# A change to a kernel

A Trainium2 kernel in Tile. Each change is traced through the code before it is run; then its result is given, and at the end why.

## The inputs

From the reference program:

~~~python
D_MODEL = 2048
BATCH = 1
SEQ = 256
DEPTH = 2
GRID_W = 64
MIX_WIDTH = D_MODEL
HALF = MIX_WIDTH // 2
HEAD_DIM = 128
NA_HEADS = HALF // HEAD_DIM
NA_WIN_ROWS_MAX = 8
NA_WIN_COLS = 16
HG_HEADS = HALF // HEAD_DIM
HG_EXPAND = 128
HG_FDIM = HG_HEADS * HG_EXPAND
HG_VDIM = HALF // HG_HEADS
HG_CHUNK = 64
POOL_WINDOWS = (2, 4, 8, 16)
POOL_GROUPS = len(POOL_WINDOWS)
POOL_GROUP_DIM = HALF // POOL_GROUPS
GQA_Q_HEADS = HALF // HEAD_DIM
GQA_KV_HEADS = 2
KV_W = GQA_KV_HEADS * HEAD_DIM
Q_BLOCK = 128
ROPE_THETA = 10000.0
FFN_HIDDEN = -(-8 * D_MODEL // (3 * 256)) * 256
AB_IN = 3 * HALF + 2 * HG_FDIM + HG_FDIM + 2 * HALF
CD_IN = HALF + HALF + 2 * KV_W
N_AB = (DEPTH + 1) // 2
N_CD = DEPTH // 2
DN_ALPHA = (2 * DEPTH) ** 0.25
DN_BETA = (8 * DEPTH) ** -0.25
LN_EPS = 1e-5
RMS_EPS = 1e-6
kernel_name = "hybrid_natten_hgrn2_pool_gqa_encoder"
_drawn_inputs = setup_inputs
def setup_inputs(seed: int = 0) -> dict:
    key = jax.random.key(seed)
    ks = jax.random.split(key, 19)
    n = jax.random.normal
    f32 = jnp.float32
    return {
        "x": n(ks[0], (BATCH, SEQ, D_MODEL), f32),
        "ab_w_in": n(ks[1], (N_AB, D_MODEL, AB_IN), f32) * D_MODEL ** -0.5,
        "ab_w_out": n(ks[2], (N_AB, MIX_WIDTH, D_MODEL), f32) * (MIX_WIDTH ** -0.5 * DN_BETA),
        "na_rpb": 0.1 * n(ks[3], (N_AB, NA_HEADS, 2 * NA_WIN_ROWS_MAX - 1, 2 * NA_WIN_COLS - 1), f32),
        "hg_lb_logits": 0.5 * n(ks[4], (N_AB, HG_FDIM), f32),
        "hg_norm_w": 1.0 + 0.1 * n(ks[5], (N_AB, HALF), f32),
        "cd_w_in": n(ks[6], (N_CD, D_MODEL, CD_IN), f32) * D_MODEL ** -0.5,
        "cd_w_out": n(ks[7], (N_CD, MIX_WIDTH, D_MODEL), f32) * (MIX_WIDTH ** -0.5 * DN_BETA),
        "pool_w": n(ks[8], (N_CD, POOL_GROUPS, POOL_GROUP_DIM, POOL_GROUP_DIM), f32) * POOL_GROUP_DIM ** -0.5,
        "pool_scale": 1.0 + 0.1 * n(ks[9], (N_CD, HALF), f32),
        "d_q_norm": 1.0 + 0.1 * n(ks[10], (N_CD, HEAD_DIM), f32),
        "d_k_norm": 1.0 + 0.1 * n(ks[11], (N_CD, HEAD_DIM), f32),
        "ln_mix_g": 1.0 + 0.1 * n(ks[12], (DEPTH, D_MODEL), f32),
        "ln_mix_b": 0.02 * n(ks[13], (DEPTH, D_MODEL), f32),
        "ffn_w_gate": n(ks[14], (DEPTH, D_MODEL, FFN_HIDDEN), f32) * D_MODEL ** -0.5,
        "ffn_w_up": n(ks[15], (DEPTH, D_MODEL, FFN_HIDDEN), f32) * D_MODEL ** -0.5,
        "ffn_w_down": n(ks[16], (DEPTH, FFN_HIDDEN, D_MODEL), f32) * (FFN_HIDDEN ** -0.5 * DN_BETA),
        "ln_ffn_g": 1.0 + 0.1 * n(ks[17], (DEPTH, D_MODEL), f32),
        "ln_ffn_b": 0.02 * n(ks[18], (DEPTH, D_MODEL), f32),
    }
def setup_inputs(seed=0):
    import zlib
    import numpy as np
    out = dict(_drawn_inputs(seed))
    spreads = {}
    factors = {'na_rpb': 8.0, 'hg_norm_w': 3.546, 'd_q_norm': 8.0, 'd_k_norm': 8.0, 'pool_scale': 2.727}
    for name, (base, spread) in spreads.items():
        noise = np.random.default_rng([zlib.crc32(name.encode()), seed]).standard_normal(out[name].shape)
        drawn = base * np.exp(spread * noise) if base else spread * noise
        out[name] = __import__('jax').numpy.asarray(drawn.astype(out[name].dtype))
    for name, factor in factors.items():
        out[name] = (out[name] * factor).astype(out[name].dtype)
    return out
~~~

## The kernel

This version passes the check below. Parts that the changes do not touch are left out, as marked.

~~~python
import math
from contextlib import ExitStack
import numpy as np
import concourse.bass as bass
import concourse.tile as tile
from concourse import mybir
from concourse._compat import with_exitstack
from concourse.masks import make_identity
F32 = mybir.dt.float32
F32R = mybir.dt.float32r
I32 = mybir.dt.int32
AF = mybir.ActivationFunctionType
ALU = mybir.AluOpType
PSUM = bass.MemoryType.PSUM
P = 128
T = 256
NT = T // P
D = 2048
KT = D // P
NCH = 512
HEADS = 8
HID = 5632
NHC = HID // NCH
GRID_W = 64
NA_COLS = 16
POOL_WINDOWS = (2, 4, 8, 16)
EDGE = max(POOL_WINDOWS) // 2
LEVELS = (1, 2, 4, 8, 16, 32, 64)
ALPHA = 4.0 ** 0.25
LN_EPS = 1e-5
RMS_EPS = 1e-6
QSCALE = 128 ** -0.5
FILL = -3.0e38
A_Q, A_K, A_V, H_Q, H_FF, H_FB, H_I, H_G = (8 * i for i in range(8))
def ab_plan():
    def chunk(kind, i):
        if kind in ("g", "v"):
            return [(H_G if kind == "g" else A_V) + 4 * i + a for a in range(4)]
        first, second = {"hgz": (H_FF, H_FB), "hgq": (H_Q, H_I), "qk": (A_Q, A_K)}[kind]
        return [first + 2 * i, first + 2 * i + 1, second + 2 * i, second + 2 * i + 1]
    return [((kind, i), chunk(kind, i)) for kind, i in AB_ORDER]
def cd_plan():
    return [
        ("kv", list(range(16, 20))),
        (("q", 0), list(range(8, 12))),
        (("c", 0), list(range(0, 4))),
        (("q", 1), list(range(12, 16))),
        (("c", 1), list(range(4, 8))),
    ]
AB_ORDER = (('hgz', 0), ('hgq', 0), ('hgz', 1), ('hgq', 1), ('g', 0), ('v', 0), ('qk', 0), ('qk', 1), ('hgz', 2), ('hgq', 2), ('hgz', 3), ('hgq', 3), ('v', 1), ('qk', 2), ('qk', 3), ('g', 1))
AB_OUT_GROUPS = (2, 0, 1, 3)
CD_OUT_GROUPS = (2, 0, 1, 3)
FIRST_STEP = 5
HELD = 6
FREE = 7
PHASES = ((0, 1, 2), (3, 4, 5, 6), (7, 8, 9, 10))
@with_exitstack
def trunk(ctx: ExitStack, tc: tile.TileContext, a, out):
    nc = tc.nc
    mult, add, sub = ALU.mult, ALU.add, ALU.subtract
    cp = ctx.enter_context(tc.tile_pool(name="cp", bufs=1))
    wp = ctx.enter_context(tc.tile_pool(name="wp", bufs=1))
    ap_ = ctx.enter_context(tc.tile_pool(name="acts", bufs=1))
    sm = ctx.enter_context(tc.tile_pool(name="sm", bufs=4))
    ps = ctx.enter_context(tc.tile_pool(name="ps", bufs=1, space=PSUM))
    mhalf = cp.tile([P, 32], F32, name="mhalf")[:, :8]
    nc.gpsimd.memset(mhalf, -0.5)
    ident = cp.tile([P, P], F32, name="ident")
    make_identity(nc, ident)
    def acc():
        return ps.tile([P, NCH], F32, tag="acc", name="acc", bufs=3)
    def trp():
        return ps.tile([P, NCH], F32, tag="tr", name="tr", bufs=2)
    def mxp():
        return ps.tile([P, NCH], F32, tag="mx", name="mx", bufs=3)
    def transpose(o, src, eye):
        return nc.tensor.transpose(o, src, eye)
    def split(hi, lo, src):
        nc.scalar.copy(hi, src)
        nc.vector.tensor_tensor(lo, src, hi.bitcast(F32), op=sub)
    pending = []
    rings = [(wp, 6)]
    turn = [0]
    def open_ring(pool, bufs):
        rings.append((pool, bufs))
        turn[0] = -12
    ahead = []
    held = [0]
    last_load = [None]
    first = [True]
    def load_half(src, between=()):
        behind = ahead if held[0] > 0 else ()
        held[0] -= 1
        slots = [r for r in rings for _ in range(r[1])]
        pool, bufs = rings[0] if turn[0] < 0 else slots[turn[0] * 3 % len(slots) if len(slots) % 3 else turn[0] % len(slots)]
        turn[0] += 1
        with tc.high_priority(offset=400):
            raw = wp.tile([P, 2, NCH], F32, tag="raw", name="raw", bufs=4)
            hi = pool.tile([P, 2, NCH], F32R, tag="whi", name="whi", bufs=bufs)
            lo = pool.tile([P, 2, NCH], F32R, tag="wlo", name="wlo", bufs=bufs)
            parts = 1 + len(between)
            n = 2 // parts
            for i in range(parts):
                if i:
                    between[i - 1]()
                s = slice(i * n, (i + 1) * n)
                load = nc.sync.dma_start(raw[:, s, :], src[:, s, :])
                if first[0]:
                    tc.keep_in_program_order(load)
                last_load[0] = load.ins
                with ExitStack() as order:
                    for ins in behind:
                        order.enter_context(tc.issue_after(ins))
                    split(hi[:, s, :], lo[:, s, :], raw[:, s, :])
        return hi, lo
    def mm_chunk(halves, lhs, outs, tok_major=False, after=None, before=None):
        n = len(halves)
        loaded = []
        def step():
            if next(pending[0], None) is None:
                pending.pop()
        def mms(i, tok, pin=False):
            hi, lo = loaded[i]
            k0 = halves[i][1]
            for kk in range(2):
                xh, xl = lhs(tok, k0 + kk)
                first = i == 0 and kk == 0
                last = i == n - 1 and kk == 1
                mm3(outs[tok], (xh, xl), (hi[:, kk, :], lo[:, kk, :]), first, last, pin)
        if tok_major:
            for i, (src, _) in enumerate(halves):
                if pending and i >= FREE:
                    held[0] = 1
                loaded.append(load_half(src))
            for tok in range(NT):
                for i in range(n):
                    if pending and i >= FIRST_STEP:
                        step()
                    mms(i, tok, True)
                    if pending and tok == 0:
                        held[0] = HELD
                while pending:
                    step()
                if after:
                    after(tok)
        else:
            for i, (src, _) in enumerate(halves):
                loaded.append(load_half(src, before(i) if before else ()))
                for tok in range(NT):
                    mms(i, tok)
            if after:
                for tok in range(NT):
                    after(tok)
    def rstd_of(var, n, scale=None, eps=LN_EPS):
        r = sm.tile([P, 8], F32, tag="rstd", name="rstd", bufs=6)
        if scale is None:
            nc.vector.tensor_scalar(r[:, :n], var, eps, None, op0=add)
        else:
            nc.vector.tensor_scalar(r[:, :n], var, scale, eps, op0=mult, op1=add)
        nc.gpsimd.tensor_tensor(r[:, :n], r[:, :n], mhalf[:, :n], op=ALU.pow)
        return r
    def new_xT():
        xh = [ap_.tile([P, KT, P], F32R, tag=f"xTh{t}", name=f"xTh{t}") for t in range(NT)]
        xl = [ap_.tile([P, KT, P], F32R, tag=f"xTl{t}", name=f"xTl{t}") for t in range(NT)]
        return xh, xl
    def new_yT():
        yh = ap_.tile([P, 4, T], F32R, tag="yTh", name="yTh", bufs=4)
        yl = ap_.tile([P, 4, T], F32R, tag="yTl", name="yTl", bufs=4)
        return yh, yl
    def x_lhs(xT):
        return lambda tok, k: (xT[0][tok][:, k, :], xT[1][tok][:, k, :])
    def y_lhs(groups):
        def f(tok, k):
            g = groups[k // 4]
            s = slice(tok * P, (tok + 1) * P)
            return g[0][:, k % 4, s], g[1][:, k % 4, s]
        return f
    def transpose4(src, hi, lo):
        t = trp()
        for k in range(4):
            transpose(t[:, k * P : (k + 1) * P], src[:, k * P : (k + 1) * P], ident)
        v = t.rearrange("p (k t) -> p k t", k=4)
        split(hi, lo, v)
    def split_tile(pool, shape, src, tag, bufs=1):
        hi = pool.tile(shape, F32R, tag=tag + "h", name=tag + "h", bufs=bufs)
        lo = pool.tile(shape, F32R, tag=tag + "l", name=tag + "l", bufs=bufs)
        if src is not None:
            split(hi, lo, src)
        return hi, lo
    def mm3(o, lhs, rhs, start, stop, pin=False):
        for n, (a, b) in enumerate(((1, 0), (0, 0), (0, 1))):
            ins = nc.tensor.matmul(o, lhs[a], rhs[b], start=start and n == 0, stop=stop and n == 2)
            if pin:
                tc.keep_in_program_order(ins)
    def at(pair, *ix):
        return pair[0][ix], pair[1][ix]
    def residual_tools(res, gam, bet, betT):
        stats = [sm.tile([P, 4, 6], F32, tag=f"st{t}", name=f"st{t}", bufs=1) for t in range(NT)]
        def evac(tok, n, psum, start, last):
            r = res[tok][:, n * NCH : (n + 1) * NCH]
            if start:
                nc.vector.scalar_tensor_tensor(r, r, ALPHA, psum, op0=mult, op1=add)
            else:
                nc.vector.tensor_tensor(r, r, psum, op=add)
            if last:
                nc.vector.bn_stats(stats[tok][:, n, :], r)
        def norm(tok, xT=None, out_rows=None):
            mv = sm.tile([P, 2], F32, tag="mv", name="mv", bufs=2)
            nc.vector.bn_aggr(mv, stats[tok])
            rstd = rstd_of(mv[:, 1:2], 1)
            def cols(j):
                s = slice(j * NCH, (j + 1) * NCH)
                return res[tok][:, s], gam[:, s], bet[:, s]
            def centre(j):
                r, g, _ = cols(j)
                return nc.vector.scalar_tensor_tensor(r, r, mv[:, 0:1], g, op0=sub, op1=mult)
            def scale(j):
                r, _, b = cols(j)
                return nc.vector.scalar_tensor_tensor(r, r, rstd[:, 0:1], b, op0=mult, op1=add)
            def store(j):
                nc.sync.dma_start(out_rows[tok * P : (tok + 1) * P, j * NCH : (j + 1) * NCH], cols(j)[0])
            if out_rows is None:
                for j in range(4):
                    dve = centre(j)
                for j in range(4):
                    r = cols(j)[0]
                    act = nc.scalar.activation(r, r, AF.Copy, scale=rstd[:, 0:1])
                ahead[:] = [dve.ins, act.ins]
                pending.append(flip(tok, xT))
            else:
                for j in (3, 0, 1):
                    tc.keep_in_program_order(centre(j))
                r, _, b = cols(3)
                nc.scalar.activation(r, r, AF.Copy, scale=rstd[:, 0:1])
                nc.gpsimd.tensor_tensor(r, r, b, op=add)
                for j in (0, 1, 2):
                    if j == 2:
                        tc.keep_in_program_order(centre(j))
                    tc.keep_in_program_order(scale(j))
                    store(j)
                store(3)
        def flip(tok, xT):
            for j in range(4):
                s = slice(j * NCH, (j + 1) * NCH)
                r = res[tok][:, s]
                with tc.high_priority(offset=1000):
# ... lines 247 to 249 left out
                    for part in range(2):
                        for k in range(4):
                            hi, lo = xT[0][tok][:, 4 * j + k, :], xT[1][tok][:, 4 * j + k, :]
                            tk, bk = t[:, k * P : (k + 1) * P], betT[:, 4 * j + k : 4 * j + k + 1]
                            if part == 0:
                                nc.scalar.activation(hi, tk, AF.Identity, bias=bk)
                            else:
                                nc.vector.scalar_tensor_tensor(lo, tk, bk, hi.bitcast(F32), op0=add, op1=sub)
                nc.gpsimd.tensor_tensor(r, r, bet[:, s], op=add)
                yield j
        return evac, norm
    def load_gb(pool, i, which):
        g = pool.tile([P, D], F32, tag="gam", name="gam", bufs=1)
        b = pool.tile([P, D], F32, tag="bet", name="bet", bufs=1)
        nc.sync.dma_start(g, a[f"ln_{which}_g"][i : i + 1, :].to_broadcast([P, D]))
        nc.sync.dma_start(b, a[f"ln_{which}_b"][i : i + 1, :].to_broadcast([P, D]))
        bT = pool.tile([P, 64], F32, tag="betT", name="betT", bufs=1)[:, :KT]
        nc.sync.dma_start(bT, a[f"ln_{which}_bT"][i])
        return g, b, bT
    def out_proj(w, order, groups, res, gb):
        evac, norm = residual_tools(res, *gb)
        lhs = y_lhs(groups)
        xT = new_xT()
        for n in range(4):
            outs = [acc() for _ in range(NT)]
            halves = [(w[n, 2 * g + i], 4 * g + 2 * i) for g in order for i in range(2)]
            def after(tok):
                with tc.high_priority(offset=1000 if n == 3 else 0):
                    evac(tok, n, outs[tok], True, True)
                    if n == 3:
                        norm(tok, xT)
            mm_chunk(halves, lhs, outs, tok_major=(n == 3), after=after)
        return xT
    def ffn(fp, layer, xT, res, gb, last):
        evac, norm = residual_tools(res, *gb)
        lhs = x_lhs(xT)
        new = None if last else new_xT
        nxt = [None]
        for pi, chunks in enumerate(PHASES):
            groups = {}
            for c in chunks:
                first = pi == 0 and c == 0
                gouts = [acc() for _ in range(NT)]
                sil = {}
                def silu(tok):
                    sil[tok] = fp.tile([P, NCH], F32, tag="sil", name="sil", bufs=3)
                    nc.scalar.activation(sil[tok], gouts[tok], AF.Silu)
                mm_chunk([(a[f"gate{layer}"][c, i], 2 * i) for i in range(8)], lhs, gouts, tok_major=first, after=silu)
                uouts = [acc() for _ in range(NT)]
                groups[c] = new_yT()
                def gated(tok):
                    nc.vector.tensor_tensor(sil[tok], sil[tok], uouts[tok], op=mult)
                    s = slice(tok * P, (tok + 1) * P)
                    transpose4(sil[tok], groups[c][0][:, :, s], groups[c][1][:, :, s])
                mm_chunk([(a[f"up{layer}"][c, i], 2 * i) for i in range(8)], lhs, uouts, after=gated)
            end = pi == len(PHASES) - 1
            if end and not last:
                nxt[0] = new_xT()
            gl = [groups[c] for c in chunks]
            for n in range(4):
                outs = [acc() for _ in range(NT)]
                halves = [(a[f"down{layer}"][n, 2 * c + i], 4 * ci + 2 * i) for ci, c in enumerate(chunks) for i in range(2)]
                def after(tok):
                    with tc.high_priority(offset=1000 if end and n == 3 else 0):
                        evac(tok, n, outs[tok], pi == 0, end)
                        if end and n == 3:
                            norm(tok, nxt[0], out if last else None)
                mm_chunk(halves, y_lhs(gl), outs, tok_major=(end and n == 3), after=after)
        return nxt[0]
    def attend(pool, probs, v_of):
        pts = []
        for p in probs:
            t = trp().rearrange("p (k q) -> p k q", k=NT)
            for kt in range(NT):
                for qt in range(NT):
                    transpose(t[:, kt, qt * P : (qt + 1) * P], p[:, qt, kt * P : (kt + 1) * P], ident)
            pts.append(split_tile(pool, [P, NT, T], t, "pt", 2))
        o = mxp().rearrange("p (h q) -> p h q", h=2)
        for h, pt in enumerate(pts):
            for kt in range(NT):
                mm3(o[:, h, :], v_of(h, kt), at(pt, slice(None), kt), kt == 0, kt == NT - 1)
        return o
    def exp_rows(pool, src, nm):
        e = pool.tile([P, NT, T], F32, tag="e", name="e", bufs=2)
        z = sm.tile([P, NT], F32, tag="z", name="z")
        for qt in range(NT):
            nc.scalar.activation(e[:, qt, :], src[:, qt, :], AF.Exp, bias=nm[:, qt : qt + 1], accum_out=z[:, qt : qt + 1])
        rz = sm.tile([P, NT], F32, tag="rz", name="rz")
        nc.vector.reciprocal(rz, z)
        for qt in range(NT):
            nc.vector.tensor_scalar(e[:, qt, :], e[:, qt, :], rz[:, qt : qt + 1], None, op0=mult)
        return e
    def ab_mixer(mp, xT, yT):
        def load_x(i):
            if i % 2:
                return ()
            x0 = mp.tile([P, NT, 4, P], F32, tag=("nat", "nat", "att", "obn")[i // 2], name="x0", bufs=2 - i // 4)
            s = slice(2 * i, 2 * i + 4)
            def part(tok):
                with tc.high_priority(offset=400):
                    tc.keep_in_program_order(nc.sync.dma_start(x0[:, tok], a["xT"][tok, :, s, :]))
                    split(xT[0][tok][:, s, :], xT[1][tok][:, s, :], x0[:, tok])
# ... lines 352 to 356 left out
        masks = mp.tile([P, len(LEVELS) + 1, P], I32, name="masks", bufs=1)
        colmask = mp.tile([P, GRID_W], F32, name="colmask", bufs=1)
        normw = mp.tile([P, HEADS * P], F32, name="normw", bufs=1)
        lg, ex, rs, lbp, lb, om = (sm.tile([P, HEADS], F32, name=n, bufs=1) for n in ("lg", "ex", "rs", "lbp", "lb", "om"))
        def constants_in():
            first[0] = False
            with tc.issue_after(last_load[0]):
                nc.sync.dma_start(lg, a["lb_logits"])
                nc.sync.dma_start(masks, a["level_masks"])
                nc.sync.dma_start(normw, a["hg_norm_w"][0:1, :].to_broadcast([P, HEADS * P]))
                nc.sync.dma_start(colmask, a["col_mask"])
            nc.vector.tensor_tensor(ex, lg, lg, op=sub)
            nc.scalar.activation(ex, ex, AF.Exp)
            nc.vector.reciprocal(rs, ex)
            nc.vector.tensor_tensor(lbp, ex, rs, op=mult)
            nc.vector.tensor_tensor(lb, lbp, lbp, op=sub)
            nc.vector.tensor_scalar(om, lb, -1.0, 1.0, op0=mult, op1=add)
        lhs = x_lhs(xT)
        obn, hg, vn = {}, {}, {}
        def pair(tag, bufs=2):
            return mp.tile([P, 2, T], F32, tag=tag, name=tag, bufs=bufs)
        def nat(outs, scale=None):
            t = mp.tile([P, NT, NCH], F32, tag="nat", name="nat", bufs=2)
            for tok in range(NT):
                if scale is None:
                    nc.scalar.copy(t[:, tok, :], outs[tok])
                else:
                    nc.scalar.activation(t[:, tok, :256], outs[tok][:, :256], AF.Copy, scale=scale)
                    nc.scalar.copy(t[:, tok, 256:], outs[tok][:, 256:])
            return t
        def pairT(t, col):
            q = trp().rearrange("p (h t) -> p h t", h=2)
            for h in range(2):
                for tok in range(NT):
                    transpose(
                        q[:, h, tok * P : (tok + 1) * P], t[:, tok, col + h * P : col + (h + 1) * P], ident
                    )
            return q
# ... lines 395 to 409 left out
        def hgq(i, outs):
            st = hg.pop(i)
            Pf, Pb, kf, kb = st["Pf"], st["Pb"], st["kf"], st["kb"]
            t = mp.tile([P, NT, 256], F32, tag="nat", name="natq", bufs=2)
            v = mp.tile([P, NT, 256], F32, tag="hv", name="hv", bufs=1)
# ... lines 415 to 425 left out
            att = mp.tile([P, 2, 4, P], F32, tag="att", name="att", bufs=1)
            def scores(kk, qq, cross):
                m = mxp().rearrange("p (g t) -> p g t", g=4)
                for h in range(2):
# ... lines 430 to 439 left out
            def mask(l):
                return masks[:, l : l + 1, :].to_broadcast([P, 4, P])
            for l, m in enumerate(LEVELS + (P,)):
                def cut(x, which):
                    return x.rearrange("p h (b w m) -> p (h b) w m", w=2, m=m)[:, :, which, :]
# ... lines 445 to 458 left out
                    def total(x, which, e):
                        return cut(x, which)[:, :, e : e + 1].to_broadcast([P, g, m])
# ... lines 461 to 478 left out
            ss = sm.tile([P, 4], F32, tag="ss", name="ss")
            j = mp.tile([P, P], F32, tag="junk", name="junk", bufs=1)
# ... lines 481 to 485 left out
            if i % 2 == 0:
                obn[i // 2] = mp.tile([P, NT, NCH], F32, tag="obn", name="obn", bufs=1)
# ... lines 488 to 501 left out
        def gate(j, outs):
            for tok in range(NT):
                sg = mp.tile([P, NCH], F32, tag="gsg", name="gsg", bufs=1)
                nc.scalar.activation(sg, outs[tok], AF.Sigmoid)
                nc.vector.tensor_tensor(sg, sg, outs[tok], op=mult)
                nc.vector.tensor_tensor(sg, sg, obn[j][:, tok, :], op=mult)
                s = slice(tok * P, (tok + 1) * P)
                transpose4(sg, yT[2 + j][0][:, :, s], yT[2 + j][1][:, :, s])
        def vals(j, outs):
            vn[j] = split_tile(mp, [P, NT, NCH], None, "av")
            for tok in range(NT):
                split(vn[j][0][:, tok, :], vn[j][1][:, tok, :], outs[tok])
        def natten(i, outs):
# ... lines 515 to 518 left out
            for h in range(2):
                bias = mp.tile([P, NT, T], F32, tag="bias", name="bias", bufs=2)
# ... lines 521 to 529 left out
            for h in range(2):
                bias = biases[h]
                s_ps = mxp().rearrange("p (q k) -> p q k", q=NT)
                for qt in range(NT):
                    q = at(qT, slice(None), h, slice(qt * P, (qt + 1) * P))
                    mm3(s_ps[:, qt, :], q, at(kT, slice(None), h), True, True)
                mx = sm.tile([P, NT], F32, tag="mx", name="mx")
                for qt in range(NT):
                    nc.vector.tensor_tensor_reduce(
# ... lines 539 to 542 left out
                        scalar=FILL,
                        op0=add,
                        op1=ALU.max,
                        accum_out=mx[:, qt : qt + 1],
                    )
                nm = sm.tile([P, NT], F32, tag="nm", name="nm")
                nc.vector.tensor_scalar(nm, mx, -1.0, None, op0=mult)
                probs.append(exp_rows(mp, bias, nm))
            col = [((2 * i + h) % 4) * P for h in range(2)]
            o = attend(mp, probs, lambda h, kt: at(vn[i // 2], slice(None), kt, slice(col[h], col[h] + P)))
            g, k0 = i // 2, 2 * (i % 2)
            split(yT[g][0][:, k0 : k0 + 2, :], yT[g][1][:, k0 : k0 + 2, :], o)
        do = {"hgz": hgz, "hgq": hgq, "g": gate, "v": vals, "qk": natten}
        for c, ((kind, i), _) in enumerate(ab_plan()):
            outs = [acc() for _ in range(NT)]
            mm_chunk([(a["ab_in"][c, n], 2 * n) for n in range(8)], lhs, outs, before=load_x if c == 0 else None)
            if c == 0:
                constants_in()
            do[kind](i, outs)
    def cd_mixer(mp, xT, yT):
        cc = mp.tile([P, NT, P], F32, name="cc", bufs=1)
        sn = mp.tile([P, NT, P], F32, name="sn", bufs=1)
        nc.sync.dma_start(cc, a["rope_cos"])
        nc.sync.dma_start(sn, a["rope_sin"])
        nw = {}
        for n in ("q", "k"):
            nw[n] = mp.tile([P, P], F32, name=f"nw{n}", bufs=1)
            nc.sync.dma_start(nw[n], a[f"d_{n}_norm"][0:1, :].to_broadcast([P, P]))
        nc.vector.tensor_scalar(nw["q"], nw["q"], QSCALE, None, op0=mult)
        pscale = mp.tile([P, 64], F32, name="pscale", bufs=1)[:, :8]
        nc.sync.dma_start(pscale, a["pool_scale"])
        rcount = mp.tile([P, 4, 2, EDGE], F32, name="rcount", bufs=1)
        nc.sync.dma_start(rcount, a["rcount"])
        band = mp.tile([P, 4, NT, T], F32R, name="band", bufs=1)
        for g in range(0, 4, 2):
            s = slice(g, g + 2)
            raw = wp.tile([P, 2, NT, T], F32, tag="raw", name="braw", bufs=4)
            nc.sync.dma_start(raw, a["band"][:, s])
            nc.scalar.copy(band[:, s], raw)
        lhs = x_lhs(xT)
        st = {}
        def normed(src, nh, w, tok):
            ss = sm.tile([P, 4], F32, tag="ss", name="ss")
            j = mp.tile([P, P], F32, tag="junk", name="junk", bufs=1)
# ... lines 587 to 589 left out
            x = mp.tile([P, 4, P], F32, tag="rx", name="rx", bufs=2)
            for h in range(nh):
                nc.vector.scalar_tensor_tensor(x[:, h, :], src[:, h, :], rstd[:, h : h + 1], w, op0=mult, op1=mult)
            y = mp.tile([P, 4, P], F32, tag="ry", name="ry", bufs=1)
# ... lines 594 to 606 left out
        def kv(outs):
            v = split_tile(mp, [P, NT, 256], None, "dv")
            t = trp().rearrange("p (h t) -> p h t", h=2)
            for tok in range(NT):
                split(v[0][:, tok, :], v[1][:, tok, :], outs[tok][:, 256:])
                x = normed(outs[tok][:, :256].rearrange("p (h d) -> p h d", d=P), 2, nw["k"], tok)
                for h in range(2):
                    transpose(t[:, h, tok * P : (tok + 1) * P], x[:, h, :], ident)
            st["v"], st["kT"] = v, split_tile(mp, [P, 2, T], t, "dkT")
        def q(j, outs):
# ... lines 617 to 624 left out
            for hp in range(2):
                probs = []
                for h in range(2):
# ... lines 628 to 631 left out
                    nm = sm.tile([P, NT], F32, tag="nm", name="nm")
# ... lines 633 to 636 left out
        def pool(j, outs):
            c = split_tile(mp, [P, NT, NCH], None, "cn")
            for tok in range(NT):
                split(c[0][:, tok, :], c[1][:, tok, :], outs[tok])
            for gg in range(2):
                g = 2 * j + gg
                pw = mp.tile([P, 2, T], F32, tag="pw", name="pw", bufs=2)
                nc.sync.dma_start(pw, a["pool_w"][:, g])
                pt_ps = mxp().rearrange("p (c t) -> p c t", c=2)
                for ct in range(2):
                    col = gg * 256 + ct * P
                    for tt in range(NT):
                        for e in (1, 0):
                            nc.tensor.matmul(
                                pt_ps[:, ct, :],
                                c[e][:, tt, col : col + P],
                                band[:, g, tt, :],
                                start=(tt == 0 and e == 1),
                                stop=(tt == NT - 1 and e == 0),
                            )
                pt = mp.tile([P, 2, T], F32, tag="ppt", name="ppt", bufs=1)
                nc.vector.tensor_copy(pt, pt_ps)
                for e, s in ((0, slice(0, EDGE)), (1, slice(T - EDGE, T))):
                    nc.vector.tensor_tensor(
                        pt[:, :, s], pt[:, :, s], rcount[:, g : g + 1, e, :].to_broadcast([P, 2, EDGE]), op=mult
                    )
                y_ps = mxp().rearrange("p (c t) -> p c t", c=2)
                for dt in range(2):
                    for ct in range(2):
                        w = pw[:, ct, dt * P : (dt + 1) * P]
                        nc.tensor.matmul(y_ps[:, dt, :], w, pt[:, ct, :], start=(ct == 0), stop=(ct == 1))
                for dt in range(2):
                    k = 2 * gg + dt
                    sc = pscale[:, 2 * g + dt : 2 * g + dt + 1]
                    hi, lo = yT[j][0][:, k, :], yT[j][1][:, k, :]
                    nc.scalar.activation(hi, y_ps[:, dt, :], AF.Identity, scale=sc)
                    nc.vector.scalar_tensor_tensor(lo, y_ps[:, dt, :], sc, hi.bitcast(F32), op0=mult, op1=sub)
        for c, (kind, _) in enumerate(cd_plan()):
            outs = [acc() for _ in range(NT)]
            mm_chunk([(a["cd_in"][c, n], 2 * n) for n in range(8)], lhs, outs, tok_major=(c == 0))
            if kind == "kv":
                kv(outs)
            elif kind[0] == "q":
                q(kind[1], outs)
            else:
                pool(kind[1], outs)
    xT = new_xT()
    yT = [new_yT() for _ in range(4)]
    with tc.tile_pool(name="ab", bufs=1) as mp:
        ab_mixer(mp, xT, yT)
    rp = ctx.enter_context(tc.tile_pool(name="res", bufs=1))
    res = [rp.tile([P, D], F32, name=f"res{t}") for t in range(NT)]
    for tok in range(NT):
        nc.sync.dma_start(res[tok], a["x"][tok * P : (tok + 1) * P, :])
    open_ring(ctx.enter_context(tc.tile_pool(name="wx", bufs=1)), 2)
    with tc.tile_pool(name="f0", bufs=1) as fp:
        open_ring(fp, 3)
        xT = out_proj(a["ab_out"], AB_OUT_GROUPS, yT, res, load_gb(fp, 0, "mix"))
        xT = ffn(fp, 0, xT, res, load_gb(fp, 0, "ffn"), False)
    rings.pop()
    yT = [new_yT() for _ in range(4)]
    with tc.tile_pool(name="cd", bufs=1) as mp:
        cd_mixer(mp, xT, yT)
    with tc.tile_pool(name="f1", bufs=1) as fp:
        open_ring(fp, 3)
        xT = out_proj(a["cd_out"], CD_OUT_GROUPS, yT, res, load_gb(fp, 1, "mix"))
        ffn(fp, 1, xT, res, load_gb(fp, 1, "ffn"), True)
def constants():
    i = np.arange(P)
    x = i[:, None] ^ i[None, :]
    masks = np.stack([(x >= m) & (x < 2 * m) for m in LEVELS] + [x == 0], axis=1).astype(np.int32)
    col = np.arange(GRID_W)
    start = np.clip(col - NA_COLS // 2, 0, GRID_W - NA_COLS)
    inside = (col[None, :] >= start[:, None]) & (col[None, :] < start[:, None] + NA_COLS)
    colmask = np.tile(np.where(inside, 0.0, FILL), (2, 1)).astype(np.float32)
    pos = np.arange(T)
    band = np.zeros((4, T, T), np.float32)
    rcount = np.ones((4, T), np.float32)
    for g, w in enumerate(POOL_WINDOWS):
        lo, hi = np.clip(pos - w // 2, 0, T), np.clip(pos + w // 2, 0, T)
        for t in range(T):
            n = hi[t] - lo[t]
            band[g, lo[t] : hi[t], t] = 1.0 if n < w else 1.0 / w
            band[g, t, t] -= n if n < w else 1.0
            if n < w:
                rcount[g, t] = np.float32(1.0) / np.float32(n)
    rcount = np.stack([rcount[:, :EDGE], rcount[:, -EDGE:]], axis=1)
    band = band.reshape(4, NT, P, T).transpose(2, 0, 1, 3)
    nf = P // 4
    inv = (np.float32(10000.0) ** (-np.arange(nf, dtype=np.float32) / np.float32(nf))).astype(np.float32)
    row, c = (pos // GRID_W).astype(np.float32), (pos % GRID_W).astype(np.float32)
    ang = np.concatenate([row[:, None] * inv, c[:, None] * inv], axis=-1)
    cos, sin = np.cos(ang), np.sin(ang)
    cc = np.repeat(cos, 2, axis=-1)
    sn = np.stack([-sin, sin], axis=-1).reshape(T, P)
    lay = lambda t: t.reshape(NT, P, P).transpose(1, 0, 2)
    return {
        "level_masks": masks,
        "col_mask": colmask,
        "band": band,
        "rcount": np.tile(rcount, (P, 1, 1, 1)),
        "rope_cos": lay(cc),
        "rope_sin": lay(sn),
    }
def pieces(w, blocks=None):
    k, n = w.shape
    if blocks is None:
        v = w.reshape(k // 256, 2, P, n // NCH, NCH).transpose(3, 0, 2, 1, 4)
    else:
        v = w.reshape(k // 256, 2, P, n // P, P)[:, :, :, blocks, :]
        v = v.reshape(k // 256, 2, P, n // NCH, NCH).transpose(3, 0, 2, 1, 4)
    return np.ascontiguousarray(v)
def layout(i):
    f = {k: np.asarray(v) for k, v in i.items()}
    x = f["x"][0]
    col = np.arange(GRID_W)
    shift = np.clip(col[None, :] - col[:, None] + NA_COLS - 1, 0, 2 * NA_COLS - 2)
    rel = f["na_rpb"][0][:, 4:11]
    m = {
        "x": x,
        "xT": x.T.reshape(KT, P, NT, P).transpose(2, 1, 0, 3),
        "ab_in": pieces(f["ab_w_in"][0], [b for _, bl in ab_plan() for b in bl]),
        "ab_out": pieces(f["ab_w_out"][0]),
        "na_bias": rel[:, :, shift].transpose(0, 2, 1, 3),
        "lb_logits": f["hg_lb_logits"].reshape(HEADS, P).T,
        "hg_norm_w": f["hg_norm_w"],
        "cd_in": pieces(f["cd_w_in"][0], [b for _, bl in cd_plan() for b in bl]),
        "cd_out": pieces(f["cd_w_out"][0]),
        "pool_w": f["pool_w"][0].reshape(4, 2, P, 256).transpose(2, 0, 1, 3),
        "pool_scale": f["pool_scale"].reshape(8, P).T,
        "d_q_norm": f["d_q_norm"],
        "d_k_norm": f["d_k_norm"],
        "ln_mix_g": f["ln_mix_g"],
        "ln_mix_b": f["ln_mix_b"],
        "ln_ffn_g": f["ln_ffn_g"],
        "ln_ffn_b": f["ln_ffn_b"],
        "ln_mix_bT": f["ln_mix_b"].reshape(2, KT, P).transpose(0, 2, 1),
        "ln_ffn_bT": f["ln_ffn_b"].reshape(2, KT, P).transpose(0, 2, 1),
    }
    for l in range(2):
        m[f"gate{l}"] = pieces(f["ffn_w_gate"][l])
        m[f"up{l}"] = pieces(f["ffn_w_up"][l])
        m[f"down{l}"] = pieces(f["ffn_w_down"][l])
    m.update(constants())
    return {f"in_{k}": np.ascontiguousarray(v) for k, v in m.items()}
def build(nc, arrays):
    args = {}
    for name, v in arrays.items():
        t = nc.dram_tensor(name, v.shape, mybir.dt.from_np(v.dtype), kind="ExternalInput")
        args[name[3:]] = t.ap()
    out = nc.dram_tensor("out", (T, D), F32, kind="ExternalOutput").ap()
    with tile.TileContext(nc, schedule_with_timeline_sim=True) as tc:
        trunk(tc, args, out)
def kernel(**inputs):
    import concourse.bacc as bacc
    from concourse.bass_utils import run_bass_kernel_spmd
    arrays = layout(inputs)
    nc = bacc.Bacc("TRN2", target_bir_lowering=False, num_devices=1, dynamic_dma_scratch_size=1024)
    build(nc, arrays)
    r = run_bass_kernel_spmd(nc, [arrays], core_ids=[0])
    return r.results[0]["out"].reshape(1, T, D)
~~~

## The check

Each version is built for the chip and then run in the instruction-level simulator with its race detector on. The run must end, and the outputs must be finite and agree with the reference within bounds. A version can fail by a data race, a semaphore race, a deadlock, NaN or inf, wrong values, a read of memory that it has not written, or a refusal by the build. The simulator fills memory that was never written with NaN and refuses most reads of bytes that still belong to an earlier tile. Tile gives a tile its slot at its first write; tiles of one tag take their slots in the order in which the code first writes them, while other ready work may be reordered; a deadlock over slots is found when the kernel is built. The race detector takes semaphore waits and drains, with what follows from them, as order. Queue order serves between TensorE's matmuls and transposes, except in the row-tile case below; on another engine it does not order a compute instruction's write after an earlier compute instruction's read, whatever the distance. It also counts as data races, when nothing orders them, two engines on one PSUM bank and 32-partition quadrant, reads included; two matmuls from different row tiles of one tiling mode into one bank and quadrant; and two Pool instructions in which different Q7 cores both read or both write the same 16 partitions, the cores being counted from each operand's start partition. A wait on an engine's compute instruction covers its earlier compute instructions. Most reads of SBUF or PSUM bytes last written under another tensor's name are refused, padding included.

## Change 1, to the kernel above

~~~diff
--- before.py
+++ after.py
@@ -54,6 +54,8 @@
 HELD = 6
 FREE = 7
 PHASES = ((0, 1, 2), (3, 4, 5, 6), (7, 8, 9, 10))
+PAIRS = (0, 1, 5, 2, 3, 6, 4, 7)
+SEVEN = (5, 6, 7)
 @with_exitstack
 def trunk(ctx: ExitStack, tc: tile.TileContext, a, out):
     nc = tc.nc
@@ -62,24 +64,35 @@
     wp = ctx.enter_context(tc.tile_pool(name="wp", bufs=1))
     ap_ = ctx.enter_context(tc.tile_pool(name="acts", bufs=1))
     sm = ctx.enter_context(tc.tile_pool(name="sm", bufs=4))
-    ps = ctx.enter_context(tc.tile_pool(name="ps", bufs=1, space=PSUM))
+    banks = {}
+    def open_banks(kind):
+        if banks:
+            banks["stack"].close()
+        stack = ctx.enter_context(ExitStack())
+        pool = stack.enter_context(tc.tile_pool(name="ps", bufs=1, space=PSUM, reuse_waits="tile"))
+        banks.update(stack=stack, pool=pool, kind=kind, side=0)
+    def bank(tag, bufs):
+        return banks["pool"].tile([P, NCH], F32, tag=tag, name=tag, bufs=bufs)
+    def side_bank(other=False):
+        return bank("ab"[banks["side"] ^ other] + "side", 4)
+    open_banks("uses")
     mhalf = cp.tile([P, 32], F32, name="mhalf")[:, :8]
     nc.gpsimd.memset(mhalf, -0.5)
     ident = cp.tile([P, P], F32, name="ident")
     make_identity(nc, ident)
     def acc():
-        return ps.tile([P, NCH], F32, tag="acc", name="acc", bufs=3)
+        return bank("acc", 3) if banks["kind"] == "uses" else side_bank()
     def trp():
-        return ps.tile([P, NCH], F32, tag="tr", name="tr", bufs=2)
+        return bank("tr", 2) if banks["kind"] == "uses" else side_bank(True)
     def mxp():
-        return ps.tile([P, NCH], F32, tag="mx", name="mx", bufs=3)
+        return bank("mx", 3)
     def transpose(o, src, eye):
         return nc.tensor.transpose(o, src, eye)
     def split(hi, lo, src):
         nc.scalar.copy(hi, src)
         nc.vector.tensor_tensor(lo, src, hi.bitcast(F32), op=sub)
     pending = []
-    rings = [(wp, 6)]
+    rings = [(wp, 4)]
     turn = [0]
     def open_ring(pool, bufs):
         rings.append((pool, bufs))
@@ -113,6 +126,8 @@
                         order.enter_context(tc.issue_after(ins))
                     split(hi[:, s, :], lo[:, s, :], raw[:, s, :])
         return hi, lo
+    def two(k):
+        return k, k + 1
     def mm_chunk(halves, lhs, outs, tok_major=False, after=None, before=None):
         n = len(halves)
         loaded = []
@@ -121,9 +136,8 @@
                 pending.pop()
         def mms(i, tok, pin=False):
             hi, lo = loaded[i]
-            k0 = halves[i][1]
             for kk in range(2):
-                xh, xl = lhs(tok, k0 + kk)
+                xh, xl = lhs(tok, halves[i][1][kk])
                 first = i == 0 and kk == 0
                 last = i == n - 1 and kk == 1
                 mm3(outs[tok], (xh, xl), (hi[:, kk, :], lo[:, kk, :]), first, last, pin)
@@ -272,7 +286,7 @@
         xT = new_xT()
         for n in range(4):
             outs = [acc() for _ in range(NT)]
-            halves = [(w[n, 2 * g + i], 4 * g + 2 * i) for g in order for i in range(2)]
+            halves = [(w[n, 2 * g + i], two(4 * g + 2 * i)) for g in order for i in range(2)]
             def after(tok):
                 with tc.high_priority(offset=1000 if n == 3 else 0):
                     evac(tok, n, outs[tok], True, True)
@@ -280,42 +294,140 @@
                         norm(tok, xT)
             mm_chunk(halves, lhs, outs, tok_major=(n == 3), after=after)
         return xT
-    def ffn(fp, layer, xT, res, gb, last):
-        evac, norm = residual_tools(res, *gb)
+    def forms_of(sp, xT):
+        n = len(SEVEN)
+        k = [slice(2 * SEVEN[0] + e, 2 * SEVEN[0] + 2 * n, 2) for e in range(2)]
+        xs = sp.tile([P, NT, 2 * n, P], F32, tag="rs", name="xs", bufs=1)
+        for t in range(NT):
+            s = slice(2 * SEVEN[0], 2 * SEVEN[0] + 2 * n)
+            nc.vector.tensor_tensor(xs[:, t], xT[0][t][:, s, :].bitcast(F32), xT[1][t][:, s, :].bitcast(F32), op=add)
+        x11, x12, x21, x22 = (xs[:, t, e : 2 * n : 2, :] for t in range(2) for e in range(2))
+        fs = sp.tile([P, 4, n, P], F32, tag="z", name="fs", bufs=1)
+        e, f, g, h = (fs[:, i] for i in range(4))
+        nc.vector.tensor_tensor(e, x22, x21, op=sub)
+        nc.vector.tensor_tensor(f, e, x11, op=add)
+        nc.vector.tensor_tensor(g, x11, x21, op=sub)
+        nc.vector.tensor_tensor(h, x12, f, op=sub)
+        hi, lo = split_tile(sp, [P, 4, n, P], fs, "fm")
+        out = []
+        for i in range(n):
+            k1, k2 = 2 * SEVEN[i], 2 * SEVEN[i] + 1
+            x = lambda t, k: (xT[0][t][:, k, :], xT[1][t][:, k, :])
+            e, f, g, h = (at((hi, lo), slice(None), j, i) for j in range(4))
+            out.append({"11": x(0, k1), "12": x(0, k2), "22": x(1, k2), "e": e, "f": f, "g": g, "h": h})
+        return dict(zip(SEVEN, out))
+    def load_seven(sp, src):
+        with tc.high_priority(offset=400):
+            raw = sp.tile([P, 4, NCH], F32, tag="rs", name="rs", bufs=1)
+            hi = sp.tile([P, 7, NCH], F32R, tag="sh", name="sh", bufs=2)
+            lo = sp.tile([P, 7, NCH], F32R, tag="sl", name="sl", bufs=2)
+            z = sp.tile([P, 4, NCH], F32, tag="z", name="z", bufs=1)
+            last_load[0] = nc.sync.dma_start(raw, src).ins
+            nc.scalar.copy(hi[:, :3], raw[:, :3])
+            nc.vector.tensor_tensor(z[:, :2], raw[:, 0:3:2], raw[:, 3:4].to_broadcast([P, 2, NCH]), op=add)
+            nc.vector.tensor_tensor(z[:, 2], z[:, 0], raw[:, 2], op=add)
+            nc.vector.tensor_tensor(z[:, 3], z[:, 2], raw[:, 1], op=add)
+            nc.vector.tensor_tensor(lo[:, :3], raw[:, :3], hi[:, :3].bitcast(F32), op=sub)
+            split(hi[:, 3:], lo[:, 3:], z)
+        return lambda i: (hi[:, i, :], lo[:, i, :])
+    SEVEN_ORDER = ((0, "11", "p1"), (5, "f", "p6"), (3, "e", "p5"), (4, "g", "p7"), (1, "12", "c11"), (2, "h", "c12"), (6, "22", "c21"))
+    def unit(sp, w, lhs, forms, yT):
+        b = {n: side_bank() for n in ("c11", "c21", "c12", "c22")}
+        begun = set()
+        def product(name, x, wt, last):
+            mm3(b[name], x, wt, name not in begun, last)
+            begun.add(name)
+        sevens = [p for p in PAIRS if p in SEVEN]
+        plain = [p for p in PAIRS if p not in SEVEN]
+        for p in PAIRS:
+            if p in SEVEN:
+                if p == sevens[0]:
+                    b.update((n, side_bank(True)) for n in ("p1", "p6", "p5", "p7"))
+                wt = load_seven(sp, w[p])
+                for i, x, name in SEVEN_ORDER:
+                    product(name, forms[p][x], wt(i), p == sevens[-1])
+            else:
+                for n, ks in ((0, (2 * p, 2 * p + 1)), (1, (2 * p + 1, 2 * p))):
+                    hi, lo = load_half(w[p][:, 2 * n : 2 * n + 2])
+                    for tok in range(NT):
+                        for kk in range(2):
+                            name = f"c{tok + 1}{n + 1}"
+                            product(name, lhs(tok, ks[kk]), (hi[:, kk, :], lo[:, kk, :]), name == "c22" and p == plain[-1] and kk == 1)
+        with tc.high_priority(offset=1000):
+            g0, w_, v, x = (sp.tile([P, NCH], F32, tag=n, name=n, bufs=1) for n in ("g0", "g1", "u0", "u1"))
+            nc.scalar.copy(g0, b["p1"])
+            nc.vector.tensor_tensor(w_, g0, b["p6"], op=sub)
+            nc.vector.tensor_tensor(v, w_, b["p5"], op=add)
+            nc.vector.tensor_tensor(w_, w_, b["p7"], op=add)
+            nc.vector.tensor_tensor(x, w_, b["p5"], op=add)
+            nc.vector.tensor_tensor(g0, g0, b["c11"], op=add)
+            nc.scalar.activation(g0, g0, AF.Silu)
+            nc.vector.tensor_tensor(v, b["c12"], v, op=sub)
+            nc.vector.tensor_tensor(w_, w_, b["c21"], op=add)
+            nc.scalar.activation(w_, w_, AF.Silu)
+            nc.vector.tensor_tensor(x, b["c22"], x, op=sub)
+            banks["side"] ^= 1
+            for tok, (g, u) in enumerate(((g0, v), (w_, x))):
+                nc.vector.tensor_tensor(g, g, u, op=mult)
+                s = slice(tok * P, (tok + 1) * P)
+                transpose4(g, yT[0][:, :, s], yT[1][:, :, s])
+    def ffn(layer, xT, res, mix_pool, close_mix, last):
         lhs = x_lhs(xT)
-        new = None if last else new_xT
-        nxt = [None]
+        w = a[f"gu{layer}"]
+        def whole(c, pool, first):
+            gouts = [acc() for _ in range(NT)]
+            sil = {}
+            def silu(tok):
+                sil[tok] = pool.tile([P, NCH], F32, tag="sil", name="sil", bufs=3)
+                nc.scalar.activation(sil[tok], gouts[tok], AF.Silu)
+            mm_chunk([(w[c, i][:, :2], (2 * i, 2 * i + 1)) for i in range(8)], lhs, gouts, tok_major=first, after=silu)
+            uouts = [acc() for _ in range(NT)]
+            y = new_yT()
+            def gated(tok):
+                nc.vector.tensor_tensor(sil[tok], sil[tok], uouts[tok], op=mult)
+                s = slice(tok * P, (tok + 1) * P)
+                transpose4(sil[tok], y[0][:, :, s], y[1][:, :, s])
+            mm_chunk([(w[c, i][:, 2:], (2 * i + 1, 2 * i)) for i in range(8)], lhs, uouts, after=gated)
+            return y
+        groups = {0: whole(0, mix_pool, True)}
+        close_mix()
+        stack = ExitStack()
+        sp = stack.enter_context(tc.tile_pool(name=f"s{layer}", bufs=1))
+        open_banks("sides")
+        with tc.high_priority(offset=2000):
+            forms = forms_of(sp, xT)
+        nxt = None
         for pi, chunks in enumerate(PHASES):
-            groups = {}
+            end = pi == len(PHASES) - 1
             for c in chunks:
-                first = pi == 0 and c == 0
-                gouts = [acc() for _ in range(NT)]
-                sil = {}
-                def silu(tok):
-                    sil[tok] = fp.tile([P, NCH], F32, tag="sil", name="sil", bufs=3)
-                    nc.scalar.activation(sil[tok], gouts[tok], AF.Silu)
-                mm_chunk([(a[f"gate{layer}"][c, i], 2 * i) for i in range(8)], lhs, gouts, tok_major=first, after=silu)
-                uouts = [acc() for _ in range(NT)]
-                groups[c] = new_yT()
-                def gated(tok):
-                    nc.vector.tensor_tensor(sil[tok], sil[tok], uouts[tok], op=mult)
-                    s = slice(tok * P, (tok + 1) * P)
-                    transpose4(sil[tok], groups[c][0][:, :, s], groups[c][1][:, :, s])
-                mm_chunk([(a[f"up{layer}"][c, i], 2 * i) for i in range(8)], lhs, uouts, after=gated)
-            end = pi == len(PHASES) - 1
-            if end and not last:
-                nxt[0] = new_xT()
+                if c not in groups:
+                    groups[c] = new_yT()
+                    unit(sp, w[c], lhs, forms, groups[c])
             gl = [groups[c] for c in chunks]
+            if end:
+                stack.close()
+                open_banks("uses")
+                fp = stack.enter_context(tc.tile_pool(name=f"e{layer}", bufs=1))
+                open_ring(fp, 7)
+                gb = load_gb(fp, layer, "ffn")
+                nxt = None if last else new_xT()
+                evac, norm = residual_tools(res, *gb)
+            else:
+                evac, _ = residual_tools(res, None, None, None)
             for n in range(4):
                 outs = [acc() for _ in range(NT)]
-                halves = [(a[f"down{layer}"][n, 2 * c + i], 4 * ci + 2 * i) for ci, c in enumerate(chunks) for i in range(2)]
+                halves = [(a[f"down{layer}"][n, 2 * c + i], two(4 * ci + 2 * i)) for ci, c in enumerate(chunks) for i in range(2)]
                 def after(tok):
                     with tc.high_priority(offset=1000 if end and n == 3 else 0):
                         evac(tok, n, outs[tok], pi == 0, end)
                         if end and n == 3:
-                            norm(tok, nxt[0], out if last else None)
+                            norm(tok, nxt, out if last else None)
                 mm_chunk(halves, y_lhs(gl), outs, tok_major=(end and n == 3), after=after)
-        return nxt[0]
+            if not end:
+                banks["side"] ^= 1
+        rings.pop()
+        stack.close()
+        return nxt
     def attend(pool, probs, v_of):
         pts = []
         for p in probs:
@@ -555,7 +667,7 @@
         do = {"hgz": hgz, "hgq": hgq, "g": gate, "v": vals, "qk": natten}
         for c, ((kind, i), _) in enumerate(ab_plan()):
             outs = [acc() for _ in range(NT)]
-            mm_chunk([(a["ab_in"][c, n], 2 * n) for n in range(8)], lhs, outs, before=load_x if c == 0 else None)
+            mm_chunk([(a["ab_in"][c, n], two(2 * n)) for n in range(8)], lhs, outs, before=load_x if c == 0 else None)
             if c == 0:
                 constants_in()
             do[kind](i, outs)
@@ -673,7 +785,7 @@
                     nc.vector.scalar_tensor_tensor(lo, y_ps[:, dt, :], sc, hi.bitcast(F32), op0=mult, op1=sub)
         for c, (kind, _) in enumerate(cd_plan()):
             outs = [acc() for _ in range(NT)]
-            mm_chunk([(a["cd_in"][c, n], 2 * n) for n in range(8)], lhs, outs, tok_major=(c == 0))
+            mm_chunk([(a["cd_in"][c, n], two(2 * n)) for n in range(8)], lhs, outs, tok_major=(c == 0))
             if kind == "kv":
                 kv(outs)
             elif kind[0] == "q":
@@ -682,25 +794,32 @@
                 pool(kind[1], outs)
     xT = new_xT()
     yT = [new_yT() for _ in range(4)]
-    with tc.tile_pool(name="ab", bufs=1) as mp:
-        ab_mixer(mp, xT, yT)
+    with tc.tile_pool(name="wab", bufs=1) as wab:
+        rings.append((wab, 2))
+        with tc.tile_pool(name="ab", bufs=1) as mp:
+            ab_mixer(mp, xT, yT)
+    rings.pop()
     rp = ctx.enter_context(tc.tile_pool(name="res", bufs=1))
     res = [rp.tile([P, D], F32, name=f"res{t}") for t in range(NT)]
     for tok in range(NT):
         nc.sync.dma_start(res[tok], a["x"][tok * P : (tok + 1) * P, :])
-    open_ring(ctx.enter_context(tc.tile_pool(name="wx", bufs=1)), 2)
-    with tc.tile_pool(name="f0", bufs=1) as fp:
-        open_ring(fp, 3)
-        xT = out_proj(a["ab_out"], AB_OUT_GROUPS, yT, res, load_gb(fp, 0, "mix"))
-        xT = ffn(fp, 0, xT, res, load_gb(fp, 0, "ffn"), False)
+    def layer_end(i, w, groups, yT, last):
+        stack = ExitStack()
+        fp = stack.enter_context(tc.tile_pool(name=f"f{i}", bufs=1))
+        open_ring(fp, 7)
+        def close():
+            rings.pop()
+            stack.close()
+        xT = out_proj(w, groups, yT, res, load_gb(fp, i, "mix"))
+        return ffn(i, xT, res, fp, close, last)
+    xT = layer_end(0, a["ab_out"], AB_OUT_GROUPS, yT, False)
+    yT = [new_yT() for _ in range(4)]
+    with tc.tile_pool(name="wcd", bufs=1) as wcd:
+        open_ring(wcd, 4)
+        with tc.tile_pool(name="cd", bufs=1) as mp:
+            cd_mixer(mp, xT, yT)
     rings.pop()
-    yT = [new_yT() for _ in range(4)]
-    with tc.tile_pool(name="cd", bufs=1) as mp:
-        cd_mixer(mp, xT, yT)
-    with tc.tile_pool(name="f1", bufs=1) as fp:
-        open_ring(fp, 3)
-        xT = out_proj(a["cd_out"], CD_OUT_GROUPS, yT, res, load_gb(fp, 1, "mix"))
-        ffn(fp, 1, xT, res, load_gb(fp, 1, "ffn"), True)
+    layer_end(1, a["cd_out"], CD_OUT_GROUPS, yT, True)
 def constants():
     i = np.arange(P)
     x = i[:, None] ^ i[None, :]
@@ -746,6 +865,9 @@
         v = w.reshape(k // 256, 2, P, n // P, P)[:, :, :, blocks, :]
         v = v.reshape(k // 256, 2, P, n // NCH, NCH).transpose(3, 0, 2, 1, 4)
     return np.ascontiguousarray(v)
+def pairs(gate, up):
+    g, u = (w.reshape(KT // 2, 2, P, w.shape[1] // NCH, NCH).transpose(3, 0, 2, 1, 4) for w in (gate, up))
+    return np.ascontiguousarray(np.concatenate([g, u[:, :, :, ::-1]], axis=3))
 def layout(i):
     f = {k: np.asarray(v) for k, v in i.items()}
     x = f["x"][0]
@@ -774,8 +896,7 @@
         "ln_ffn_bT": f["ln_ffn_b"].reshape(2, KT, P).transpose(0, 2, 1),
     }
     for l in range(2):
-        m[f"gate{l}"] = pieces(f["ffn_w_gate"][l])
-        m[f"up{l}"] = pieces(f["ffn_w_up"][l])
+        m[f"gu{l}"] = pairs(f["ffn_w_gate"][l], f["ffn_w_up"][l])
         m[f"down{l}"] = pieces(f["ffn_w_down"][l])
     m.update(constants())
     return {f"in_{k}": np.ascontiguousarray(v) for k, v in m.items()}
~~~

### Trace

**Step 1. The diff, hunk by hunk.**
- `PAIRS`, `SEVEN`: the order of the 8 contraction pairs, and the three done by seven products.
- Banks: one PSUM pool, closed and reopened as "uses" (acc 3, tr 2, mx 3) or "sides" (aside 4, bside 4), `reuse_waits="tile"`.
- `rings = [(wp, 4)]`: tags whi/wlo of wp drop from 6 to 4 slots.
- `two`, `halves[i][1][kk]`: k indices become explicit pairs.
- `forms_of`, `load_seven`, `unit`: new tags rs, z, fmh/fml, sh, sl, g0, g1, u0, u1.
- `ffn`: `whole` for chunk 0, `unit` for 1 to 10, pools f, s, e in turn.
- Bottom: `wab` ring of 2 by `rings.append`; `layer_end` with `open_ring(fp, 7)`; `wcd` with `open_ring(wcd, 4)`.
- `pairs`, `gu{l}`: gate and reversed up in one array.

**Step 2. Do the seven products give gate and up?** `pairs` yields [11, 8, P, 4, 512] with slots g1, g2, u2, u1. `z` holds z0 = g1+u1, z1 = u2+u1, z2 = z0+u2, z3 = z2+g2. The forms are e = x22-x21, f = e+x11, g = x11-x21, h = x12-f.
- Gate, token tile 0: p1 + c11 = x11·g1 + x12·g2.
- `v = p1 - p6 + p5` = -x11(u1+u2) - (x22-x21)u2, and c12 - v = x11·u1 + x12·u2.
- `w_ = p1 - p6 + p7` = x21·g1 - x22(g1+u1+u2). Adding c21 = x22·z3 gives x21·g1 + x22·g2.
- `x = w_ + p5` is taken before c21 joins `w_`: -x21·u1 - x22·u2, and c22 - x is up for tile 1.

The algebra closes. Plain pairs take slots 2:4 (u2, u1) with `ks = (2p+1, 2p)`, which agrees.

**Step 3. Start and stop flags.** `plain` is 0, 1, 2, 3, 4 in issue order and `sevens` is 5, 6, 7. c22 is written only by plain pairs and stops at p = 4, tok 1, n 1, kk 1. The other seven names stop at p = 7, where each occurs once. `name not in begun` starts each bank once, and each tile has a whole bank, so no `first_mm` clears another group's bits.

**Step 4. Banks.** "uses" is 3+2+3 = 8; "sides" is 4+4 = 8. In the first unit (side 0), c11, c21, c12, c22 take aside and p1, p6, p5, p7 take bside. First writes follow creation: plain p = 0 writes c11, c21, c12, c22; p = 5 writes p1, p6, p5, p7. After `banks["side"] ^= 1` the two `trp()` tiles take aside, after the c reads in the code. The second unit's c tiles take bside, whose p reads come earlier. Phase 0 has 2 units, so side returns to 0 and the down accumulators take aside while the last transposes hold bside. No cycle of slots appears. Every VectorE instruction in the evacuation has one PSUM tensor input, as the Trainium skill requires, and none of these is on GpSimd.

**Step 5. Space in phase s0, close to full.** cp 128+512 = 640. wp 16384+16384+16384 = 49152. acts 32768+32768 = 65536. res 16384. Visible sm tiles, at 32-byte padding, come to 1280. The s pool: rs 8192, z 8192, fm 12288, sh 28672, sl 28672, four 2048 tiles 8192, sum 94208. Total 227200. The active 224 KiB is 229376; less the 1024 named by `dynamic_dma_scratch_size=1024` it is 228352. That leaves 1152 if that setting is the only reserve. f holds 56 KiB of ring, gam, bet, betT and sil, about 78.25 KiB, which is smaller. In cd, wp 48 plus wcd 32 equals the old 64 + 16 KiB.

**Step 6. New names: who writes them first?** xs comes from xT after `whole`'s token-major chunk has drained the mix flips. fs slots 0 to 3 are all written before `split_tile`. In `load_seven`, `hi[:, :3]`, `lo[:, :3]` and `[:, 3:]` together cover all seven. The stats of the non-final `residual_tools` are never written, because `last` is false there, and never read, because `norm` is called only if `end and n == 3`. No unwritten byte is read.

**Step 7. Ring slots in token-major chunks.** With `tok_major`, all 8 `load_half` calls are traced first; then `mms(0..7, 0)` and `mms(0..7, 1)`, all with `mms(i, tok, True)`, hence `tc.keep_in_program_order(ins)`. Each half is read by both token tiles, so its slot is free only after `mms(i, 1)`. Therefore all 8 halves must have slots at once. Which chunks have them?
- `out_proj` n = 3: `open_ring(fp, 7)` set turn to -12; n = 0 uses 8 loads and n = 1 uses 4 more, so turn is 0 midway through n = 1. At n = 3 turn runs 12 to 19 over 11 slots, `turn*3 % 11`: eight different slots.
- `whole(0)` gate: turn 20 to 27 over the same 11, again distinct.
- Last down product, n = 3: `open_ring(fp, 7)` for e, 8 halves per n, so again turn 12 to 19 over 11.

These close.

**Step 8. The fourth such chunk: cd, c = 0.** The call is `tok_major=(c == 0)`. The new lines before it are `open_ring(wcd, 4)` and `cd_mixer(mp, xT, yT)`. `open_ring` is unchanged: `rings.append((pool, bufs))` and `turn[0] = -12`. In `load_half`, `pool, bufs = rings[0] if turn[0] < 0`. Nothing else loads a half before this chunk: the band load uses only tag raw. So the loads see turn -12, -11, ..., -5, all negative, and all 8 go to wp with `bufs=4`. The four wcd slots are not touched.

Does 4 + 4 = 8 help? For the slot count alone it would, with turn at 0 or above. The kernel before had no `open_ring` here; turn was positive and the 6 + 2 slots were each visited once.

**Step 9. The cycle by hand.** Halves 0 to 3 fill wp's four whi slots. `mms(0,0)` to `mms(3,0)` can run. `mms(4,0)` reads half 4. Half 4's first write, `nc.scalar.copy(hi, src)`, needs the slot of half 0. Half 0's last reader is `mms(0,1)`. `mms(0,1)` comes after `mms(7,0)` and so after `mms(4,0)` in the code, and both are kept in program order. Thus `mms(4,0)` waits for half 4, half 4 waits for `mms(0,1)`, and `mms(0,1)` waits for `mms(4,0)`.

Could the pending flip break it? Its steps start at `i >= FIRST_STEP`; they write xT, `res` and PSUM tiles and release no whi slot. Could another slot be chosen? Only at turn 0, four loads after this chunk's last. The cycle stands, and wlo repeats it.

**Step 10. The remaining places.** The ab ring is added with `rings.append((wab, 2))`, leaving turn at 0, and no ab chunk is token-major. Units and early down products run on wp's 4 slots half by half, both token tiles before the next load, so slots free in order. The inner lines of `flip` and `cd_mixer` are left out, but loads and pinned matmuls are printed.

**Step 11. Weighing.** The arithmetic, flags, banks and first writes hold; the space sum is tight but fits by the visible bytes. The certain fault is the slot cycle at the first cd chunk: eight halves that must live together are sent to four slots, under any schedule that honours the pinned order. It should show as a deadlock while the kernel is built. The remaining doubt is how strictly `keep_in_program_order` binds two matmuls into different banks.

Verdict before the run: it deadlocks (chance of passing: 8 in 100).

### Result

The version deadlocked.

~~~text
DeadlockException: Deadlock detected!
Tile whi_9895 (needed by I-9898, InstTensorCopy from kernel.py::92) is waiting for a slot of tag 'whi' (without tag= or offset=, a tile's tag is its name) of pool 'wp' (bufs=4); all of that tag's slots are held by whi_9871, whi_9877, whi_9883, whi_9889.
Tile raw_9906 (needed by I-9909, InstDMACopy from kernel.py::120) is waiting for a slot of tag 'raw' (without tag= or offset=, a tile's tag is its name) of pool 'wp' (bufs=4); all of that tag's slots are held by braw_9862, braw_9865, raw_9894, raw_9900.
If the tiles on a line above must be live at the same time, raise bufs= for their tag or give some of them another tag.
  line 916, in kernel: build(nc, arrays)
  line 909, in build: with tile.TileContext(nc, schedule_with_timeline_sim=True) as tc:
~~~

## Trying a fix

Steps 8 and 9 found this. whi_9895 is half 4; whi_9871 to whi_9889 are halves 0 to 3 in wp. raw_9894 and raw_9900 wait behind it. The held braw tiles likely show cd bytes awaiting the pending flip, so wcd must also predate e0.

~~~diff
--- before.py
+++ after.py
@@ -408,6 +408,8 @@
                 stack.close()
                 open_banks("uses")
+                if not last:
+                    open_ring(carry.enter_context(tc.tile_pool(name="wcd", bufs=1)), 4)
                 fp = stack.enter_context(tc.tile_pool(name=f"e{layer}", bufs=1))
-                open_ring(fp, 7)
+                open_ring(fp, 7 if last else 3)
                 gb = load_gb(fp, layer, "ffn")
                 nxt = None if last else new_xT()
@@ -813,11 +815,11 @@
         xT = out_proj(w, groups, yT, res, load_gb(fp, i, "mix"))
         return ffn(i, xT, res, fp, close, last)
+    carry = ExitStack()
     xT = layer_end(0, a["ab_out"], AB_OUT_GROUPS, yT, False)
     yT = [new_yT() for _ in range(4)]
-    with tc.tile_pool(name="wcd", bufs=1) as wcd:
-        open_ring(wcd, 4)
-        with tc.tile_pool(name="cd", bufs=1) as mp:
-            cd_mixer(mp, xT, yT)
+    with tc.tile_pool(name="cd", bufs=1) as mp:
+        cd_mixer(mp, xT, yT)
     rings.pop()
+    carry.close()
     layer_end(1, a["cd_out"], CD_OUT_GROUPS, yT, True)
 def constants():
~~~

Layer 0 ends with 4 + 4 + 3 = 11 ring slots, the same space as 4 + 7. The cd chunk then starts at turn 20 over eight slots, and turn*3 % 8 visits each once. No half lies on bytes of bet or betT that the pending flip still reads. Pools still close in reverse order. The remaining risk is a fault after this point, in layer 1, or a race or wrong value in the seven products. Chance of passing: 75 in 100.

The patched version passed the check.

The run confirms that eight cd halves over `wp` and `wcd` close the fault, on the simulator and not on a chip. "so wcd must also predate e0" is not shown: opening `wcd` earlier was not tested apart from dropping the reset, and the reading of the `braw` tiles rests partly on left-out lines of `flip`. The patch cures the fault. It gives up four of the seven slots of layer 0's own end ring to `wcd`; the total stays 11. No other printed place needs it.

## Why change 1 failed

The rule comes from the code: halves that a token-major chunk keeps live together each need a slot among those that `load_half` really selects, and a negative turn selects `wp` alone. Before the change no `open_ring` stood between layer 0's loads and this chunk, so its turn was positive and the eight loads were spread over 6 + 2 slots.

On a chip. The build stops while the instructions are being ordered, so no program exists and nothing reaches a chip.

The trace in hindsight. Steps 8 and 9 decided it.

One step is false in a detail. Step 9 says turn 0 comes "four loads after this chunk's last"; the last load is at turn -5, so turn 0 is the fifth load after it. Nothing rests on this.

The 227200 bytes, the 11-slot visits and the seven-product algebra hold when recomputed. The doubt in step 11 over how strictly `keep_in_program_order` binds is settled for this case, since the build did stop. The trace did not foresee the raw slots held by the band tiles. Why they were still held is not settled. With the reset before the cd chunk the cycle of step 9 stands wherever `wcd` is opened, so dropping the reset was needed; whether `wcd` also had to be opened before the layer's end pool is not shown.

To carry over. When a change shrinks a base ring or calls a helper that also resets a selection counter, run the counter through the next chunk that must hold all its loads at once and count the slots actually chosen, not the slots that exist.
